# Low part of the split weights in the first two FFN output groups: negated by the scalar engine and completed by an accumulating DMA from the gpsimd queue

A Trainium2 kernel in raw Bass, reviewed for correctness before it was run.

## The reference

~~~python
import jax, jax.numpy as jnp
from jax import lax
import numpy as np
D_MODEL = 1024
BATCH = 1
SEQ = 512
DEPTH = 1
DEC_BATCH = 8
DEC_SEQ = 8
PAST_LEN = 4096
PAGE_SIZE = 128
D_CONV = D_MODEL // 2
CONV_W = 31
N_HEADS = 4
HEAD_DIM = D_MODEL // N_HEADS
D_MLSTM = N_HEADS * HEAD_DIM
D_FF = -(-8 * D_MODEL // (3 * 256)) * 256
CHUNK = 64
EPS = 1e-6
D_IN = 2 * D_CONV + 4 * D_MLSTM + 2 * N_HEADS + 2 * D_MODEL
kernel_name = "hybrid_conformer_mlstm_decode_step"
def _split_points():
    sizes = [D_CONV, D_CONV, D_MLSTM, D_MLSTM, D_MLSTM, D_MLSTM, N_HEADS, N_HEADS, D_MODEL, D_MODEL]
    pts, acc = [], 0
    for s in sizes[:-1]:
        acc += s
        pts.append(acc)
    return pts
def _rmsnorm(x, g):
    xf = x.astype(jnp.float32)
    y = xf * lax.rsqrt(jnp.mean(xf * xf, axis=-1, keepdims=True) + EPS)
    return (y * g.astype(jnp.float32)).astype(x.dtype)
def _layernorm(x, g, b):
    xf = x.astype(jnp.float32)
    mu = jnp.mean(xf, axis=-1, keepdims=True)
    var = jnp.mean(jnp.square(xf - mu), axis=-1, keepdims=True)
    y = (xf - mu) * lax.rsqrt(var + EPS)
    return (y * g.astype(jnp.float32) + b.astype(jnp.float32)).astype(x.dtype)
def _causal_depthwise(buf, a, w, b):
    full = jnp.concatenate([buf.astype(a.dtype), a], axis=1)
    y = lax.conv_general_dilated(full, w[:, None, :].astype(a.dtype), window_strides=(1,),
                                 padding='VALID', dimension_numbers=('NWC', 'WIO', 'NWC'),
                                 feature_group_count=a.shape[-1])
    return y + b.astype(a.dtype), full[:, -(CONV_W - 1):]
def _mlstm_chunkwise(q, k, v, log_i, log_f, C0, n0, m0):
    B, H, T, Dh = q.shape
    L = CHUNK if T >= CHUNK else T
    nc = -(-T // L)
    pad = nc * L - T
    q = jnp.pad(q, ((0, 0), (0, 0), (0, pad), (0, 0)))
    k = jnp.pad(k, ((0, 0), (0, 0), (0, pad), (0, 0)))
    v = jnp.pad(v, ((0, 0), (0, 0), (0, pad), (0, 0)))
    log_i = jnp.pad(log_i, ((0, 0), (0, 0), (0, pad)), constant_values=-jnp.inf)
    log_f = jnp.pad(log_f, ((0, 0), (0, 0), (0, pad)))
    def to_chunks(t):
        t = t.reshape((B, H, nc, L) + t.shape[3:])
        return jnp.moveaxis(t, 2, 0)
    xs = (to_chunks(q), to_chunks(k), to_chunks(v), to_chunks(log_i), to_chunks(log_f))
    causal = jnp.tril(jnp.ones((L, L), dtype=bool))
    def step(carry, inp):
        C, n, m = carry
        qc, kc, vc, li, lf = inp
        bcum = jnp.cumsum(lf, axis=-1)
        D = bcum[..., :, None] - bcum[..., None, :] + li[..., None, :]
        D = jnp.where(causal, D, -jnp.inf)
        inter = bcum + m[..., None]
        m_t = jnp.maximum(inter, jnp.max(D, axis=-1))
        w_intra = jnp.exp(D - m_t[..., None])
        w_inter = jnp.exp(inter - m_t)
        s = jnp.einsum('bhjd,bhsd->bhjs', qc, kc) * w_intra
        num = (jnp.einsum('bhjs,bhsd->bhjd', s, vc)
               + w_inter[..., None] * jnp.einsum('bhvk,bhjk->bhjv', C, qc))
        nq = jnp.sum(s, axis=-1) + w_inter * jnp.einsum('bhk,bhjk->bhj', n, qc)
        h = num / jnp.maximum(jnp.abs(nq), jnp.exp(-m_t))[..., None]
        m_new = m_t[..., -1]
        w_s = jnp.exp(bcum[..., -1:] - bcum + li - m_new[..., None])
        decay = jnp.exp(bcum[..., -1] + m - m_new)
        C_new = decay[..., None, None] * C + jnp.einsum('bhs,bhsv,bhsk->bhvk', w_s, vc, kc)
        n_new = decay[..., None] * n + jnp.einsum('bhs,bhsk->bhk', w_s, kc)
        return (C_new, n_new, m_new), h
    init = (C0.astype(jnp.float32), n0.astype(jnp.float32), m0.astype(jnp.float32))
    (C1, n1, m1), hs = lax.scan(step, init, xs)
    hs = jnp.moveaxis(hs, 0, 2).reshape(B, H, nc * L, Dh)[:, :, :T]
    return hs, C1, n1, m1
def _layer(x, conv_buf, C0, n0, m0, g_mix, w_in, b_in, w_dw, b_dw, g_cn, b_cn, w_co,
           g_mn, w_o, g_fn, w_fi, w_fo):
    B, T, _ = x.shape
    h = _rmsnorm(x, g_mix)
    proj = h @ w_in + b_in
    cv, cg, q, k, v, og, ig, fg, ga, gb = jnp.split(proj, _split_points(), axis=-1)
    a = cv * jax.nn.sigmoid(cg)
    c, new_buf = _causal_depthwise(conv_buf, a, w_dw, b_dw)
    c = jax.nn.silu(_layernorm(c, g_cn, b_cn))
    conv_out = c @ w_co
    def heads(t):
        return t.reshape(B, T, N_HEADS, HEAD_DIM).transpose(0, 2, 1, 3).astype(jnp.float32)
    qh = heads(q)
    kh = heads(k) * (HEAD_DIM ** -0.5)
    vh = heads(v)
    log_i = ig.astype(jnp.float32).transpose(0, 2, 1)
    log_f = jax.nn.log_sigmoid(fg.astype(jnp.float32)).transpose(0, 2, 1)
    hm, C1, n1, m1 = _mlstm_chunkwise(qh, kh, vh, log_i, log_f, C0, n0, m0)
    mu = jnp.mean(hm, axis=-1, keepdims=True)
    var = jnp.mean(jnp.square(hm - mu), axis=-1, keepdims=True)
    hm = (hm - mu) * lax.rsqrt(var + EPS)
    hm = hm.transpose(0, 2, 1, 3).reshape(B, T, D_MLSTM) * g_mn.astype(jnp.float32)
    mlstm_out = (jax.nn.sigmoid(og.astype(jnp.float32)) * hm).astype(x.dtype)
    merged = jax.nn.sigmoid(ga) * conv_out + jax.nn.sigmoid(gb) * mlstm_out
    x = x + merged @ w_o
    h2 = _rmsnorm(x, g_fn)
    gt, up = jnp.split(h2 @ w_fi, 2, axis=-1)
    x = x + (jax.nn.silu(gt) * up) @ w_fo
    return (x, new_buf, C1.astype(C0.dtype), n1.astype(n0.dtype), m1.astype(m0.dtype))
def _trunk(x, conv_bufs, Cs, ns, ms, g_mix_norm, w_in, b_in, w_dwconv, b_dwconv, g_conv_norm,
           b_conv_norm, w_conv_out, g_mlstm_norm, w_out, g_ffn_norm, w_ffn_in, w_ffn_out, g_final):
    bufs, C_list, n_list, m_list = [], [], [], []
    for l in range(DEPTH):
        x, nb, C1, n1, m1 = _layer(x, conv_bufs[l], Cs[l], ns[l], ms[l], g_mix_norm[l], w_in[l], b_in[l],
                                   w_dwconv[l], b_dwconv[l], g_conv_norm[l], b_conv_norm[l],
                                   w_conv_out[l], g_mlstm_norm[l], w_out[l], g_ffn_norm[l],
                                   w_ffn_in[l], w_ffn_out[l])
        bufs.append(nb)
        C_list.append(C1)
        n_list.append(n1)
        m_list.append(m1)
    y = _rmsnorm(x, g_final)
    return y, jnp.stack(bufs), jnp.stack(C_list), jnp.stack(n_list), jnp.stack(m_list)
def setup_inputs(seed: int = 0) -> dict:
    key = jax.random.key(seed)
    ks = jax.random.split(key, 24)
    f32 = jnp.float32
    nrm = lambda k, shape, s: jax.random.normal(k, shape, f32) * s
    f_off = 2 * D_CONV + 4 * D_MLSTM + N_HEADS
    b_in = nrm(ks[5], (DEPTH, D_IN), 0.02)
    b_in = b_in.at[:, f_off:f_off + N_HEADS].add(3.0)
    return {
        "x_prompt": nrm(ks[0], (BATCH, SEQ, D_MODEL), 1.0),
        "x_sample": nrm(ks[1], (DEC_BATCH, DEC_SEQ, D_MODEL), 1.0),
        "cache_conv": nrm(ks[2], (DEPTH, DEC_BATCH, CONV_W - 1, D_CONV), 0.5),
        "state_mlstm_C": nrm(ks[3], (DEPTH, DEC_BATCH, N_HEADS, HEAD_DIM, HEAD_DIM), 0.05),
        "state_mlstm_n": nrm(ks[4], (DEPTH, DEC_BATCH, N_HEADS, HEAD_DIM), 0.1),
        "state_mlstm_m": nrm(ks[6], (DEPTH, DEC_BATCH, N_HEADS), 0.5),
        "g_mix_norm": 1.0 + nrm(ks[7], (DEPTH, D_MODEL), 0.02),
        "w_in": nrm(ks[8], (DEPTH, D_MODEL, D_IN), D_MODEL ** -0.5),
        "b_in": b_in,
        "w_dwconv": nrm(ks[9], (DEPTH, CONV_W, D_CONV), CONV_W ** -0.5),
        "b_dwconv": nrm(ks[10], (DEPTH, D_CONV), 0.02),
        "g_conv_norm": 1.0 + nrm(ks[11], (DEPTH, D_CONV), 0.02),
        "b_conv_norm": nrm(ks[12], (DEPTH, D_CONV), 0.02),
        "w_conv_out": nrm(ks[13], (DEPTH, D_CONV, D_MODEL), D_CONV ** -0.5),
        "g_mlstm_norm": 1.0 + nrm(ks[14], (DEPTH, D_MLSTM), 0.02),
        "w_out": nrm(ks[15], (DEPTH, D_MODEL, D_MODEL), D_MODEL ** -0.5),
        "g_ffn_norm": 1.0 + nrm(ks[16], (DEPTH, D_MODEL), 0.02),
        "w_ffn_in": nrm(ks[17], (DEPTH, D_MODEL, 2 * D_FF), D_MODEL ** -0.5),
        "w_ffn_out": nrm(ks[18], (DEPTH, D_FF, D_MODEL), D_FF ** -0.5),
        "g_final": 1.0 + nrm(ks[19], (D_MODEL,), 0.02),
    }
def reference(x_prompt, x_sample, cache_conv, state_mlstm_C, state_mlstm_n, state_mlstm_m,
              g_mix_norm, w_in, b_in, w_dwconv, b_dwconv, g_conv_norm, b_conv_norm, w_conv_out,
              g_mlstm_norm, w_out, g_ffn_norm, w_ffn_in, w_ffn_out, g_final):
    Bp = x_prompt.shape[0]
    conv0 = jnp.zeros((DEPTH, Bp, CONV_W - 1, D_CONV), x_prompt.dtype)
    C0 = jnp.zeros((DEPTH, Bp, N_HEADS, HEAD_DIM, HEAD_DIM), state_mlstm_C.dtype)
    n0 = jnp.zeros((DEPTH, Bp, N_HEADS, HEAD_DIM), state_mlstm_n.dtype)
    m0 = jnp.zeros((DEPTH, Bp, N_HEADS), state_mlstm_m.dtype)
    y_prompt, conv_p, C_p, n_p, m_p = _trunk(
        x_prompt, conv0, C0, n0, m0, g_mix_norm, w_in, b_in, w_dwconv, b_dwconv, g_conv_norm,
        b_conv_norm, w_conv_out, g_mlstm_norm, w_out, g_ffn_norm, w_ffn_in, w_ffn_out, g_final)
    y_sample, conv_s, C_s, n_s, m_s = _trunk(
        x_sample, cache_conv, state_mlstm_C, state_mlstm_n, state_mlstm_m, g_mix_norm, w_in, b_in,
        w_dwconv, b_dwconv, g_conv_norm, b_conv_norm, w_conv_out, g_mlstm_norm, w_out, g_ffn_norm,
        w_ffn_in, w_ffn_out, g_final)
    return (y_prompt, y_sample, conv_p, C_p, n_p, m_p, conv_s, C_s, n_s, m_s)
_drawn_inputs = setup_inputs
def setup_inputs(seed=0):
    import zlib
    import numpy as np
    out = dict(_drawn_inputs(seed))
    spreads = {}
    factors = {'b_dwconv': 4.055,
     'g_conv_norm': 6.853,
     'b_conv_norm': 8.0,
     'g_mlstm_norm': 8.0,
     'g_ffn_norm': 4.145,
     'g_final': 2.835}
    for name, (base, spread) in spreads.items():
        noise = np.random.default_rng([zlib.crc32(name.encode()), seed]).standard_normal(out[name].shape)
        drawn = base * np.exp(spread * noise) if base else spread * noise
        out[name] = __import__('jax').numpy.asarray(drawn.astype(out[name].dtype))
    for name, factor in factors.items():
        out[name] = (out[name] * factor).astype(out[name].dtype)
    return out
~~~

## The kernel before

This version passed the check below.

Parts that the change does not touch are left out, as marked.

~~~python
from contextlib import ExitStack
import numpy as np
import concourse.bass as bass
from concourse import mybir
F32 = mybir.dt.float32
F32R = mybir.dt.float32r
ALU = mybir.AluOpType
ACT = mybir.ActivationFunctionType
P = 128
D = 1024
KT = D // P
TP, TS = 512, 64
T = TP + TS
HALF = T // 2
SB, SL = 8, 8
SG = SB // 2
GT = SG * SL
RING = 3
NH, HD = 4, 256
VE = HD + 1
NB = TP // P
DC = 512
CT = DC // P
CW = 31
PAST = CW - 1
FF = 2816
FT = FF // P
GROUPS = (8, 8, 6)
EPS = 1e-6
BIG = 1e30
U_A = 0
N_A = 2 * CT
U_B = U_A + N_A
PER_HEAD = 10
U_GA = U_B + NH * PER_HEAD
U_CO = U_GA + KT
N_CO = KT // 2
U_O = U_CO + N_CO
U_FF = U_O + KT
U_E, U_F, Q_E = [], [], []
# ... lines 41 to 47 left out
NU = _u
V_BIAS = 0
V_GMIX = U_CO
V_GFFN = V_GMIX + KT
V_GFIN = V_GFFN + KT
V_GMN = V_GFIN + KT
V_GCN = V_GMN + KT
V_BCN = V_GCN + CT
V_BDW = V_BCN + CT
V_WDW = V_BDW + CT
NV = V_WDW + CT * CW
I_G = 0
I_EM = 5
I_WS = 10
I_OFF = 15
I_WI = 21
NI = 22
OFF = {}
# ... lines 66 to 68 left out
S_USE, T_USE, I_USE, K_USE, PV_USE, CP_USE, CS_USE, N_USE, HT_USE = 0, 5, 10, 11, 13, 18, 20, 28, 29
USES = 32
READER = ["dve"] * 5 + ["act"] * (5 + 1 + 2 + 5 + 2) + ["dve"] * (8 + 1 + 3)
ACT_USES, DVE_USES = READER.count("act"), READER.count("dve")
W_OFF = [0, 512, 896, 1152, 1280]
W_COLS = 1280 + TS
Y_POOL = 3
SQ1 = KT // 2 + 1
START = 1
C_B = START + N_A // 2
C_GA = C_B + NH * PER_HEAD // 2
C_CO = C_GA + KT // 2
C_O = C_CO + N_CO // 2
# ... lines 82 to 84 left out
C_E, C_F = [], []
# ... lines 86 to 91 left out
POOL_SET = 17
DVE_HEAD_STEPS = 89
CONV_TAPS = (4, 5, 5, 5, 4, 4, 2, 2, 0, 0)
# ... lines 95 to 107 left out
def build(nc, xT, vecs, gate_w, gate_b, cache, w_cgcv, w_head, w_ga, w_co, w_o, w_fi, w_fo0, w_fo1, w_fo2,
          st_c, st_n, st_m, y, conv_p, conv_s, cn_p, m_p, c_s, n_s, m_s):
    with ExitStack() as ctx:
# ... lines 111 to 116 left out
        def sem(name):
            return ctx.enter_context(nc.semaphore(name))
# ... lines 119 to 208 left out
        kvn_lo = nc.alloc_sbuf_tensor_at("kvn_lo", [P, 5, 2 * HD + 2], F32R, offset=kvn_base)
        assert W_OFF[NB] <= RING * 2 * HD and NB * (VE + 1) <= RING * 2 * HD
        kv_hi = nc.alloc_sbuf_tensor_at("kv_hi", [P, 2 * HD], F32R, offset=hf_base)
        kv_lo = nc.alloc_sbuf_tensor_at("kv_lo", [P, 2 * HD], F32R, offset=hf_base + 4 * 2 * HD)
# ... lines 213 to 223 left out
        hid_lo = sb("hid_lo", [8, T], F32R)
        assert place[0] <= head_base + 2 * CT * T * 4
        ps = ctx.enter_context(nc.psum_tensor("ps", [P, 8, 512], F32))
        def slot(s):
            return ps[:, 2 * s:2 * s + 2, 0:HALF]
        def bank(k):
            return ps[:, 4 + k % 4, :]
        def halves(t, j):
            if isinstance(j, int):
                return t[:, j, :].rearrange("p (b n) -> p b n", b=2)
            return t[:, bass.ds(j, 1), :].rearrange("p o (b n) -> p (o b) n", b=2)
        def flat(t):
            return t[:, :].rearrange("p (b n) -> p b n", b=2)
        def row(t, j):
            if isinstance(j, int):
                return t[:, j, :]
            return t[:, bass.ds(j, 1), :].rearrange("p o n -> p (o n)")
        def vcol(c, parts=P):
            return vec[0:parts, c:c + 1] if isinstance(c, int) else vec[0:parts, bass.ds(c, 1)]
        x_loaded = [sem(f"x_loaded{k}") for k in range(KT)]
        vec_loaded = sem("vec_loaded")
        gw_loaded = sem("gw_loaded")
        gb_loaded = sem("gb_loaded")
        m0_loaded = sem("m0_loaded")
        cache_loaded = sem("cache_loaded")
        n_loaded = sem("n_loaded")
        cs_loaded = sem("cs_loaded")
        raw_loaded = [sem(f"raw_loaded{s}") for s in range(2)]
        consts_ready = sem("consts_ready")
        masks_ready = sem("masks_ready")
        head_bufs_set = sem("head_bufs_set")
        hi_ready = sem("hi_ready")
        lo_ready = sem("lo_ready")
        unit_done = sem("unit_done")
        slot_read = [sem(f"slot_read{s}") for s in range(4)]
        sq_ready = sem("sq_ready")
        sq_added = sem("sq_added")
        sq_added_odd = sem("sq_added_odd")
        sum_done = sem("sum_done")
        xghi_ready = sem("xg_hi_ready")
        xglo_ready = sem("xg_lo_ready")
        hf_ready = sem("hf_ready")
        hhi_ready = sem("h_hi_ready")
        hlo_ready = sem("h_lo_ready")
        h2lo_ready = sem("ffn_input_lo_ready")
        sig_ready = sem("sigmoid_ready")
        a_ready = sem("a_ready")
        gstat_hi = sem("gstat_hi_ready")
        gstat_lo = sem("gstat_lo_ready")
        gates_done = sem("gates_done")
        gt_ready = sem("gt_ready")
        fabs_ready = sem("fabs_ready")
        ln_ready = sem("ln_ready")
        mrow_ready = sem("mrow_ready")
        exps_in = sem("exp_rows_ready")
        exps_out = sem("exps_done")
        turned = sem("cols_turned")
        negm_spread = sem("negm_spread")
        mdiag_ready = sem("mdiag_ready")
        w_ready = sem("w_ready")
        qm_ready = sem("qm_ready")
        gb_used = sem("gb_used")
        attn_ready = sem("attn_ready")
        act_read = sem("bank_read_by_act")
        dve_read = sem("bank_read_by_dve")
        wv_ready = sem("wv_ready")
        place_ready = sem("placement_ready")
# ... lines 291 to 333 left out
        def _(sp):
            for s in (slot_read[0], slot_read[1], act_read, dve_read, gb_used, hidlo_ready, cp_free):
                sp.sem_inc(s, START)
            sp.dma_start(vec[:, :], vecs).then_inc(vec_loaded, 16)
            sp.dma_start(gw[:, :, :], gate_w).then_inc(gw_loaded, 16)
            for k in range(KT):
                sp.dma_start(x[:, k, :], xT[:, k, :]).then_inc(x_loaded[k], 16)
                if k == 0:
                    sp.dma_start(raw[:, 0, :], w_cgcv[0]).then_inc(raw_loaded[0], 16)
            sp.dma_start(raw[:, 1, :], w_cgcv[1]).then_inc(raw_loaded[1], 16)
            sp.dma_start(gb[:, :], gate_b).then_inc(gb_loaded, 16)
            sp.dma_start(m0[:, :], st_m).then_inc(m0_loaded, 16)
            sp.dma_start(a_s[:, :, :, 0:PAST], cache).then_inc(cache_loaded, 16)
            sp.dma_start(nst[:, :, :, :], st_n).then_inc(n_loaded, 16)
            def loads(base, w, count, cols=KT * P, first=0):
                with sp.Fori(first, count // 2) as i:
                    for s in range(2):
                        sp.wait_ge(lo_ready, i * 2 + (base + s - 1))
                        sp.dma_start(raw[:, s, 0:cols], w[bass.ds(i * 2 + s, 1)].rearrange("o p n -> (o p) n"))\
                          .then_inc(raw_loaded[s], 16)
            loads(U_A, w_cgcv, N_A, first=1)
# ... lines 355 to 357 left out
            for c in range(N_CO):
                sp.wait_ge(lo_ready, U_CO + c - 1)
                sp.dma_start(raw[:, c % 2, :], w_co[c]).then_inc(raw_loaded[c % 2], 16)
                for k in range(2 * c, 2 * c + 2):
                    sp.dma_start(x[:, k, :], xT[:, k, :]).then_inc(x_reloaded, 16)
            loads(U_O, w_o, KT)
            for g, w in enumerate((w_fo0, w_fo1, w_fo2)):
                loads(U_E[g], w_fi[2 * Q_E[g]:2 * (Q_E[g] + GROUPS[g])], 2 * GROUPS[g])
                loads(U_F[g], w, KT, GROUPS[g] * P)
            for n in range(KT - Y_POOL):
                sp.wait_ge(y_ready, n + 1)
# ... lines 369 to 374 left out
        def _(pool):
# ... lines 376 to 399 left out
            steps.on(pool.affine_select(out=ident[:, :], in_=ident[:, :], compare_op=ALU.not_equal, fill=1.0,
                                        base=0, pattern=[[-1, P]], channel_multiplier=1))
            steps.on(pool.affine_select(out=cmask[:, :], in_=cmask[:, :], compare_op=ALU.is_ge, fill=-BIG,
                                        base=0, pattern=[[1, P]], channel_multiplier=-1))
            steps.on(pool.affine_select(out=smask[:, :], in_=smask[:, :], compare_op=ALU.is_ge, fill=-BIG,
                                        base=0, pattern=[[1, TS]], channel_multiplier=-1))
            steps.on(pool.affine_select(out=onehot[:, :], in_=onehot[:, :], compare_op=ALU.is_ge, fill=0.0,
                                        base=0, pattern=[[-SL, SB]], channel_multiplier=1))
            steps.on(pool.affine_select(out=sel[:, :, :], in_=sel[:, :, :], compare_op=ALU.is_equal, fill=0.0,
                                        base=0, pattern=[[-1, NH], [0, P]], channel_multiplier=1))
            steps.settle()
            sm = smask[:, :].rearrange("p (b j) -> p b j", b=SB)
            pool.affine_select(out=sm, in_=sm, compare_op=ALU.is_ge, fill=-BIG,
                               base=0, pattern=[[-SL, SB], [0, SL]], channel_multiplier=1).then_inc(masks_ready, 1)
            pool.affine_select(out=onehot[:, :], in_=onehot[:, :], compare_op=ALU.is_ge, fill=0.0,
                               base=SL - 1, pattern=[[SL, SB]], channel_multiplier=-1).then_inc(masks_ready, 1)
            for k in range(KT):
                pool.wait_ge(hhi_ready, k + 1)
# ... lines 418 to 436 left out
            def states(h, last=False):
# ... lines 438 to 448 left out
                pool.wait_ge(act_read, h * ACT_USES + (START + ACT_USES))
                pool.dma_start(cn_p[bass.ds(h, 1)].rearrange("o p k v -> (o p) k v"), cp[:, :, :])\
                    .then_inc(cp_stored, 16)
                pool.wait_ge(dve_read, h * DVE_USES + (START + 13))
                pool.dma_start(c_s[bass.ds(h, 1)].rearrange("o p b k v -> (o p) b k v"), cs[:, :, :, :])\
                    .then_inc(cs_stored, 16)
                pool.wait_ge(cs_stored, h * 16 + 16)
                pool.wait_ge(cp_stored, h * 16 + 16)
                pool.sem_inc(cp_free, 1)
                if not last:
                    pool.dma_start(cs[:, :, :, :], st_c[bass.ds(h + 1, 1)].rearrange("o p b k v -> (o p) b k v"))\
                        .then_inc(cs_loaded, 16)
            with pool.Fori(0, NH - 1) as h:
                states(h)
            states(NH - 1, last=True)
            pool.wait_ge(dve_read, START + NH * DVE_USES)
            pool.dma_start(n_s, nnew[:, :, :, :]).then_inc(out_stored, 16)
            for j in range(CT):
                pool.wait_ge(chi_ready, j + 1)
                pool.tensor_tensor(c_lo[:, j, :], conv[:, j, :], c_hi[:, j, :].bitcast(F32), ALU.subtract)\
                    .then_inc(clo_ready, 1)
            pool.wait_ge(cp_stored, 16 * NH)
            pool.wait_ge(out_stored, 16 * 5)
            with pool.Fori(0, KT) as j:
                pool.wait_ge(mhi_ready, j + 1)
                pool.tensor_tensor(row(m_lo, j), row(merged, j), row(m_hi, j).bitcast(F32), ALU.subtract)\
                    .then_inc(mlo_ready, 1)
            pool.wait_ge(rs_ready, 3)
            for g, n in enumerate(GROUPS):
                with pool.Fori(0, n // 2) as i:
                    for s in range(2):
                        pool.wait_ge(slot_read[2 * s + 1], i + (C_E[g][2 * s + 1] + 1))
                        pool.tensor_tensor(hf[:, s, :], hf[:, s, :], rs[:, :], ALU.mult).then_inc(hid_ready, 1)
                        pool.wait_ge(hidhi_ready, i * 2 + (Q_E[g] + s + 1))
                        pool.tensor_tensor(row(hid_lo, i * 2 + s), hf[:, s, :], row(hid_hi, i * 2 + s).bitcast(F32),
                                           ALU.subtract).then_inc(hidlo_ready, 1)
            pool.wait_ge(xfin_ready, KT)
            for b in range(2):
                pool.wait_ge(rs_ready, 4 + b)
                for k in range(Y_POOL):
                    at = slice(b * HALF, (b + 1) * HALF)
                    ins = pool.tensor_tensor(x[:, k, at], x[:, k, at], rs[:, at], ALU.mult)
                    if b:
                        ins.then_inc(y_pool_ready, 1)
                    else:
                        steps.on(ins)
        @block.scalar
        def _(act):
            steps = Tally(act, act_step)
            def split_hi(pair, s, first=False):
                act.wait_ge(raw_loaded[s], pair * 16 + 16)
                if not first:
                    act.wait_ge(unit_done, pair * 2 + (s - 1))
                act.activation(w_hi[:, s, :], raw[:, s, :], ACT.Copy).then_inc(hi_ready, 1)
            act.wait_ge(consts_ready, 3)
            steps.on(act.activation(warm[:, :], eps[:, :], ACT.Copy))
            act.wait_ge(vec_loaded, 16)
            for k in range(KT):
                act.wait_ge(x_loaded[k], 16)
                act.activation(xg_hi[:, k, :], x[:, k, :], ACT.Copy, scale=vcol(V_GMIX + k)).then_inc(xghi_ready, 1)
                if k >= 2:
                    act.wait_ge(sq_added_odd if k % 2 else sq_added, k // 2)
                act.activation(tmp[:, k % 2, :], x[:, k, :], ACT.Square).then_inc(sq_ready, 1)
                if k == 1:
                    split_hi(0, 0, True)
                if k == 0:
                    act.wait_ge(gw_loaded, 16)
                    act.wait_ge(pool_step, 1)
                    for g in range(2):
                        act.activation(gstat[:, :, 64 * g:64 * g + NH], gw[:, :, NH * g:NH * g + NH], ACT.Copy)\
                            .then_inc(gstat_hi, 1)
            split_hi(0, 1, True)
# ... lines 521 to 523 left out
            def norm_hi(k):
                act.wait_ge(hf_ready, k + 1)
                act.activation(h_hi[:, k, :], hf[:, k % 2, :], ACT.Copy).then_inc(hhi_ready, 1)
            def conv_gate(pair):
                act.wait_ge(slot_read[0], pair + START + 1)
# ... lines 529 to 533 left out
            for g in range(2):
                act.activation(gt[:, g, :].rearrange("p (b n) -> p b n", b=2),
                               ps[64 * g + 32:64 * g + 32 + NH, 4:6, 0:HALF], ACT.Copy).then_inc(gt_ready, 1)
            split_hi(1, 0)
            conv_gate(0)
            split_hi(1, 1)
            act.wait_ge(fabs_ready, 1)
            steps.on(act.activation(ft[:, :], ft[:, :], ACT.Exp, scale=-1.0))
            steps.settle()
            act.activation(ft[:, :], ft[:, :], ACT.Ln, bias=1.0).then_inc(ln_ready, 1)
# ... lines 544 to 546 left out
            act.wait_ge(mrow_ready, 1)
            act.activation(rows[:, I_EM * P:I_EM * P + T], mrow[:, :], ACT.Exp, scale=-1.0).then_inc(exps_out, 1)
            split_hi(3, 0)
            act.wait_ge(exps_in, 1)
# ... lines 551 to 563 left out
            def keep_negm(h):
                act.wait_ge(negm_spread, h + 1)
                act.activation(halves(negm, h), slot(3 - h % 2), ACT.Copy).then_inc(slot_read[3 - h % 2], 1)
            keep_negm(0)
            split_hi(4, 1)
# ... lines 569 to 576 left out
            act.wait_ge(slot_read[1], C_B)
            with act.Fori(0, NH) as h:
                def hi_of(j):
                    split_hi(h * (PER_HEAD // 2) + (U_B + j + 2) // 2, j % 2)
# ... lines 581 to 587 left out
                def gcol(item, parts=P):
                    return cols[0:parts, item, bass.ds(h, 1)]
                for s in range(NB):
                    act.activation(wts[:, W_OFF[s]:W_OFF[s] + P], mdiag[:, s, :], ACT.Exp, bias=gcol(I_G + s))\
                        .then_inc(w_ready, 1)
                    for t in range(s + 1, NB):
                        o = W_OFF[s] + (t - s) * P
                        act.activation(wts[:, o:o + P], negm[:, bass.ds(h, 1), t * P:t * P + P]
                                       .rearrange("p o n -> p (o n)"), ACT.Exp,
                                       bias=gcol(OFF[s, t])).then_inc(w_ready, 1)
# ... lines 598 to 603 left out
                def old_hi(b):
                    if b >= RING:
                        act.wait_ge(old_used, h * SB + (b - RING + 1))
                    act.activation(cs_hi[:, b % RING, :], cs[:, b, :, :].rearrange("p k v -> p (k v)"), ACT.Copy)\
                        .then_inc(cshi_ready, 1)
                act.wait_ge(cs_loaded, h * 16 + 16)
                for b in range(RING):
                    old_hi(b)
                for i in range(5):
                    use(T_USE + i)
                    n = P if i < NB else TS
                    act.activation(kvn[0:n, i, 0:2 * HD], bank(T_USE + i)[0:n, :], ACT.Copy).then_inc(act_read, 1)
                for b in range(RING, SB):
                    old_hi(b)
                use(I_USE)
                act.activation(inter_lo[0:TS, :], bank(I_USE)[TS:P, 0:HD], ACT.Copy)
                act.activation(inter[0:TS, :], bank(I_USE)[0:TS, 0:HD + SB], ACT.Copy).then_inc(act_read, 1)
                for g in range(2):
                    use(K_USE + g)
                    act.activation(stk[0:3 * GT, g, :], bank(K_USE + g)[0:3 * GT, :], ACT.Copy).then_inc(act_read, 1)
                act.wait_ge(dve_read, h * DVE_USES + (START + 5))
                act.activation(w2_hi[:, :], wts[:, 0:W_OFF[NB]], ACT.Copy).then_inc(pvhi_ready, 1)
                act.wait_ge(act_read, h * ACT_USES + (START + 5))
                act.activation(v_hi[:, :, :], kvn[:, 0:NB, HD:2 * HD + 2], ACT.Copy).then_inc(pvhi_ready, 1)
                for j in range(6, 8):
                    hi_of(j)
# ... lines 630 to 632 left out
                for i in range(5):
                    use(PV_USE + i)
                    n = P if i < NB else TS
                    act.activation(num[0:n, i, :], bank(PV_USE + i)[0:n, 0:VE], ACT.Copy).then_inc(act_read, 1)
                act.wait_ge(cp_free, h + START)
                for k in range(2):
                    use(CP_USE + k)
                    act.activation(cp[:, k, :], bank(CP_USE + k)[:, 0:VE], ACT.Copy).then_inc(act_read, 1)
                act.wait_ge(hvar_ready, h + 1)
                act.activation(small[:, 2, :], small[:, 1, :], ACT.Sqrt, bias=eps[:, :]).then_inc(hdev_ready, 1)
# ... lines 643 to 665 left out
            for j in range(CT):
                if j == CT // 2:
                    ga_unit(2, 0)
                act.wait_ge(cnorm_ready, j + 1)
                act.activation(conv[:, j, :], conv[:, j, :], ACT.Silu, bias=vcol(V_BCN + j), scale=vcol(V_GCN + j))\
                    .then_inc(csilu_ready, 1)
                act.wait_ge(csilu_ready, j + 1)
                act.activation(c_hi[:, j, :], conv[:, j, :], ACT.Copy).then_inc(chi_ready, 1)
            for i, s in ((2, 1), (3, 0), (3, 1)):
                ga_unit(i, s)
            act.wait_ge(out_stored, 16 * 5)
            act.wait_ge(cp_stored, 16 * NH)
            act.wait_ge(cs_stored, 16 * NH)
            with act.Fori(0, N_CO // 2) as i:
                for p in range(2):
                    for o in range(2):
                        j = i * 4 + (2 * p + o)
                        act.wait_ge(m_ready, j + 1)
                        act.activation(row(m_hi, j), row(merged, j), ACT.Copy).then_inc(mhi_ready, 1)
                        if o == 0:
                            split_hi(i + (U_CO + 2) // 2, p)
            def squares(i, base, contents, sq_base, last=False):
                for s in range(2):
                    act.wait_ge(slot_read[s], i + (contents + 1))
                    act.wait_ge(sq_added, i * 2 + (sq_base + s - 1))
                    act.activation(tmp[:, s, :], row(x, i * 2 + s), ACT.Square).then_inc(sq_ready, 1)
                    if base == U_O:
                        act.activation(row(h_hi, i * 2 + s), row(x, i * 2 + s), ACT.Copy,
                                       scale=vcol(i * 2 + (V_GFFN + s))).then_inc(hhi_ready, 1)
                    if not last:
                        split_hi(i + (base + 2) // 2, s)
                    if base != U_O:
                        act.activation(row(x, i * 2 + s), row(x, i * 2 + s), ACT.Copy,
                                       scale=vcol(i * 2 + (V_GFIN + s))).then_inc(xfin_ready, 1)
            with act.Fori(0, KT // 2) as i:
                squares(i, U_O, C_O, SQ1)
            deviation(2, sum_done, 2)
            for g, n in enumerate(GROUPS):
                with act.Fori(0, n // 2) as i:
                    for p in range(2):
                        split_hi(i * 2 + (U_E[g] // 2 + p + 1), 0)
                        act.wait_ge(slot_read[2 * p], i + (C_E[g][2 * p] + 1))
                        act.activation(tmp[:, p, :], tmp[:, p, :], ACT.Silu).then_inc(silu_ready, 1)
                        split_hi(i * 2 + (U_E[g] // 2 + p + 1), 1)
                        act.wait_ge(hid_ready, i * 2 + (Q_E[g] + p + 1))
                        act.activation(row(hid_hi, i * 2 + p), hf[:, p, :], ACT.Copy).then_inc(hidhi_ready, 1)
                if g < len(GROUPS) - 1:
                    with act.Fori(0, KT // 2) as i:
                        for s in range(2):
                            split_hi(i + (U_F[g] + 2) // 2, s)
            with act.Fori(0, KT // 2 - 1) as i:
                squares(i, U_F[-1], C_F[-1], SQ1 + KT)
            squares(KT // 2 - 1, U_F[-1], C_F[-1], SQ1 + KT, last=True)
            deviation(2, sum_done, 3)
        @block.tensor
        def _(pe):
            def unit(u, s, w, occupied, hi, lo, nkt, ready=None):
                pe.wait_ge(lo_ready, u + 1)
                pe.wait_ge(slot_read[s], occupied)
                for k in range(nkt):
                    if ready is not None:
                        ready(k)
                    for wt, parts in ((w_hi, (hi, lo)), (w_lo, (hi,))):
                        for src in parts:
                            for b in range(2):
                                last = pe.matmul(ps[:, 2 * s + b, 0:HALF], wt[:, w, k * P:k * P + P],
                                                 src[:, k, b * HALF:b * HALF + HALF],
                                                 start=(k == 0 and wt is w_hi and src is hi),
                                                 stop=(k == nkt - 1 and wt is w_lo))
                last.then_inc(unit_done, 1)
            def mean(s, weights, src, done):
                for b in range(2):
                    last = pe.matmul(ps[:, 2 * s + b, 0:HALF], weights[:, :], src[:, b * HALF:b * HALF + HALF],
                                     start=True, stop=True)
                last.then_inc(done, 1)
            pe.wait_ge(gstat_hi, 2)
            pe.wait_ge(gstat_lo, 2)
            def gate_tile(k):
                pe.wait_ge(xglo_ready, k + 1)
                for src in (xg_hi, xg_lo):
                    for b in range(2):
                        last = pe.matmul(ps[:, 4 + b, 0:HALF], gstat[:, k, :], src[:, k, b * HALF:b * HALF + HALF],
                                         start=(k == 0 and src is xg_hi), stop=(k == KT - 1 and src is xg_lo))
                if k == KT - 1:
                    last.then_inc(gates_done, 1)
            gate_tile(0)
            gate_tile(1)
            def beside_first_unit(k):
                if k + 2 < KT:
                    gate_tile(k + 2)
                elif k == KT - 1:
                    pe.wait_ge(consts_ready, 2)
                    pe.wait_ge(sq_added, SQ1)
                    mean(3, mean_d, acc, sum_done)
            unit(0, 0, 0, START, xg_hi, xg_lo, KT, ready=beside_first_unit)
            unit(1, 1, 1, START, xg_hi, xg_lo, KT)
            with pe.Fori(1, N_A // 2 - 1) as i:
                for s in range(2):
                    unit(i * 2 + s, s, s, i + START, xg_hi, xg_lo, KT)
# ... lines 765 to 782 left out
            pe.wait_ge(hlo_ready, KT)
            with pe.Fori(0, NH) as h:
                def head_unit(j, beside=None):
                    unit(h * PER_HEAD + (U_B + j), j % 2, j % 2, h * (PER_HEAD // 2) + (C_B + j // 2), h_hi, h_lo, KT,
                         ready=beside)
                def use(k):
                    samples = (S_USE + 4, T_USE + 4, PV_USE + 4, HT_USE + 2)
                    if k + 1 in samples and k >= 3:
                        read(k - 3)
                    if k in samples:
                        return
                    if k == 0:
                        pe.wait_ge(act_read, h * ACT_USES + START)
                        pe.wait_ge(dve_read, h * DVE_USES + START)
                    elif k >= 4:
                        read(k - 4)
                def read(k):
# ... lines 800 to 916 left out
            with pe.Fori(2, KT // 2) as i:
                for s in range(2):
                    ga_unit(i, s)
            def two_units(base, count_before, hi, lo, nkt, ready_sem, ready_base):
                with pe.Fori(0, KT // 2) as i:
                    for s in range(2):
# ... lines 923 to 925 left out
            with pe.Fori(0, N_CO // 2) as i:
                for p in range(2):
                    pe.wait_ge(lo_ready, i * 2 + (U_CO + p + 1))
                    for o in range(2):
                        s = 2 * p + o
# ... lines 931 to 960 left out
        def _(dve):
            steps = Tally(dve, dve_step)
            def split_lo(u, s):
                dve.wait_ge(hi_ready, u + 1)
                dve.tensor_tensor(w_lo[:, s, :], raw[:, s, :], w_hi[:, s, :].bitcast(F32), ALU.subtract)\
                    .then_inc(lo_ready, 1)
            def add_square(k):
                dve.wait_ge(sq_ready, k + 1)
# ... lines 969 to 1128 left out
            with dve.Fori(0, NH) as h:
# ... lines 1130 to 1221 left out
                for i in range(5):
                    steps.on(dve.bn_stats(stats[:, i, :], num[:, i, 0:HD]))
                em = cols[:, I_EM:I_EM + 5, bass.ds(h, 1)].rearrange("p i o -> p (i o)")
                steps.settle()
                steps.on(dve.scalar_tensor_tensor(small[:, 0, :], num[:, :, HD], -1.0, num[:, :, HD],
# ... lines 1227 to 1237 left out
                for b in range(SB):
                    use(CS_USE + b)
                    c = cs[:, b, :, :].rearrange("p k v -> p (k v)")
                    dve.scalar_tensor_tensor(c, c, dec[:, bass.ds(h, 1), b:b + 1].rearrange("p o b -> p (o b)"),
                                             bank(CS_USE + b), ALU.mult, ALU.add).then_inc(dve_read, 1)
                use(N_USE)
                nn = nnew[:, bass.ds(h, 1), :, :].rearrange("p o k b -> p (o k b)")
                dve.tensor_tensor(nn, nn, bank(N_USE)[:, 0:2 * SB], ALU.add).then_inc(dve_read, 1)
                dve.wait_ge(hdev_ready, h + 1)
# ... lines 1247 to 1284 left out
            dve.wait_ge(cdev_ready, CT)
            dve.sem_inc(slot_read[2], 1)
            dve.wait_ge(csq_ready, 1)
            dve.tensor_copy(acc[:, :], tmp[:, 0, :]).then_inc(csq_added, 1)
# ... lines 1289 to 1297 left out
                dve.tensor_tensor(conv[:, j, :], conv[:, j, :], rs[:, :], ALU.mult).then_inc(cnorm_ready, 1)
            split_lo(U_GA + 5, 1)
            with dve.Fori(2, KT // 2) as i:
                for s in range(2):
                    split_lo(i * 2 + (U_GA + s + 2), s)
            dve.wait_ge(dve_read, START + NH * DVE_USES)
            dve.wait_ge(slot_read[0], C_CO)
            dve.wait_ge(slot_read[1], C_CO)
            with dve.Fori(0, N_CO // 2) as i:
                for p in range(2):
                    for o in range(2):
                        s, j = 2 * p + o, i * 4 + (2 * p + o)
                        dve.wait_ge(unit_done if o else co_first, i * 2 + ((U_CO if o else 0) + p + 1))
                        g = halves(ga, j)
                        dve.tensor_tensor(g, slot(s), g, ALU.mult).then_inc(slot_read[s], 1)
                        dve.wait_ge(slot_read[s], i + ((C_CO, C_CO, C2_CO, C3_CO)[s] + 1))
                        m = row(merged, j)
                        dve.tensor_tensor(m, m, row(ga, j), ALU.add).then_inc(m_ready, 1)
                    split_lo(i * 2 + (U_CO + p + 2), p)
            def add_units(i, base, contents, sq_base=None, last=False):
                for s in range(2):
                    dve.wait_ge(unit_done, i * 2 + (base + s + 1))
                    xs = halves(x, i * 2 + s)
                    dve.tensor_tensor(xs, slot(s), xs, ALU.add).then_inc(slot_read[s], 1)
                    if sq_base is not None:
                        dve.wait_ge(sq_ready, i * 2 + (sq_base + s + 1))
                        dve.wait_ge(sq_added, i * 2 + (sq_base - KT + SQ1 + s))
                        dve.tensor_tensor(acc[:, :], acc[:, :], tmp[:, s, :], ALU.add).then_inc(sq_added, 1)
                    if base == U_O:
                        dve.wait_ge(hhi_ready, i * 2 + (KT + s + 1))
                        dve.scalar_tensor_tensor(row(h_lo, i * 2 + s), row(x, i * 2 + s), vcol(i * 2 + (V_GFFN + s)),
                                                 row(h_hi, i * 2 + s).bitcast(F32), ALU.mult, ALU.subtract)\
                            .then_inc(h2lo_ready, 1)
                    if not last:
                        split_lo(i * 2 + (base + s + 2), s)
            dve.wait_ge(x_reloaded, 16 * KT)
            dve.wait_ge(cstat_done, 2)
            dve.memset(acc[:, :], 0.0).then_inc(acc_zero, 1)
            dve.wait_ge(acc_zero, 1)
            with dve.Fori(0, KT // 2) as i:
                add_units(i, U_O, C_O, KT)
            def hidden(g, i, p):
                split_lo(i * 4 + (U_E[g] + 2 * p + 2), 0)
                if g == 0 and p == 0 and isinstance(i, int):
                    rstd(2, C2_NORM + 1, 3)
                    dve.wait_ge(rs_ready, 3)
                dve.wait_ge(unit_done, i * 4 + (U_E[g] + 2 * p + 1))
                dve.tensor_tensor(halves(tmp, p), slot(2 * p), flat(rs), ALU.mult).then_inc(slot_read[2 * p], 1)
                dve.wait_ge(silu_ready, i * 2 + (Q_E[g] + p + 1))
                dve.wait_ge(hidlo_ready, i * 2 + (START + Q_E[g]))
                dve.wait_ge(unit_done, i * 4 + (U_E[g] + 2 * p + 2))
                dve.tensor_tensor(halves(hf, p), slot(2 * p + 1), halves(tmp, p), ALU.mult)\
                    .then_inc(slot_read[2 * p + 1], 1)
                split_lo(i * 4 + (U_E[g] + 2 * p + 3), 1)
            for g, n in enumerate(GROUPS):
                if g == 0:
                    for p in range(2):
                        hidden(0, 0, p)
                    dve.memset(acc[:, :], 0.0).then_inc(acc_zero, 1)
                    dve.wait_ge(acc_zero, 2)
                with dve.Fori(1 if g == 0 else 0, n // 2) as i:
                    for p in range(2):
                        hidden(g, i, p)
                if g < len(GROUPS) - 1:
                    with dve.Fori(0, KT // 2) as i:
                        add_units(i, U_F[g], C_F[g])
            with dve.Fori(0, KT // 2 - 1) as i:
                add_units(i, U_F[-1], C_F[-1], 2 * KT)
            add_units(KT // 2 - 1, U_F[-1], C_F[-1], 2 * KT, last=True)
            dve.wait_ge(slot_read[2], C2_END + 1)
            for b in range(2):
# ... lines 1369 to 1374 left out
def kernel(**inputs):
    import concourse.bacc as bacc
    from concourse.bass_utils import run_bass_kernel_spmd
    a = {k: np.asarray(v) for k, v in inputs.items()}
# ... lines 1379 to 1384 left out
    sizes = [DC, DC] + [NH * HD] * 4 + [NH, NH, D, D]
    at = np.cumsum([0] + sizes)
    cut = [slice(int(at[i]), int(at[i + 1])) for i in range(len(sizes))]
    wb = {n: blocks(w_in[:, cut[i]]) for n, i in zip("cv cg q k v og ga gb".split(), (0, 1, 2, 3, 4, 5, 8, 9))}
    bb = {n: b_in[cut[i]].reshape(-1, P) for n, i in zip("cv cg q k v og ga gb".split(), (0, 1, 2, 3, 4, 5, 8, 9))}
# ... lines 1390 to 1402 left out
    ins = {
# ... lines 1404 to 1412 left out
        "w_o": blocks(a["w_out"][0]),
        "w_fi": pairs(wfi[:FT], wfi[FT:]),
        "w_fo0": blocks(wfo[rows_of[0]:rows_of[1]]),
        "w_fo1": blocks(wfo[rows_of[1]:rows_of[2]]),
        "w_fo2": blocks(wfo[rows_of[2]:rows_of[3]]),
        "st_c": a["state_mlstm_C"][0].reshape(SB, NH, HD, 2, P).transpose(1, 4, 0, 3, 2),
# ... lines 1419 to 1427 left out
    args = [nc.dram_tensor(k, v.shape, F32, kind="ExternalInput").ap() for k, v in ins.items()]
    args += [nc.dram_tensor(f"{k}_out", v, F32, kind="ExternalOutput").ap() for k, v in outs.items()]
# ... lines 1430 to 1444 left out
~~~

## The change

Each fp32 weight block is split into a rounded high part `w_hi` and a remainder `w_lo`, and until now the vector engine computed every remainder. For the eight blocks prepared during each of the first two FFN output passes, the scalar engine now writes the negated rounded weights into `w_lo`. A gpsimd DMA with `accum_op=ALU.add` then adds the unrounded block, from `raw` in group 0 and straight from DRAM in group 1. This takes 16 full-width subtractions off the vector engine while keeping `lo_ready` as the single progress counter for the matmuls and the loads.

~~~diff
--- before.py
+++ after.py
@@ -253,8 +253,10 @@
         masks_ready = sem("masks_ready")
         head_bufs_set = sem("head_bufs_set")
         hi_ready = sem("hi_ready")
         lo_ready = sem("lo_ready")
+        neg_ready = sem("negated_hi_ready")
+        lo_landed = sem("lo_landed")
         unit_done = sem("unit_done")
         slot_read = [sem(f"slot_read{s}") for s in range(4)]
         sq_ready = sem("sq_ready")
         sq_added = sem("sq_added")
@@ -481,8 +483,23 @@
                         pool.tensor_tensor(hf[:, s, :], hf[:, s, :], rs[:, :], ALU.mult).then_inc(hid_ready, 1)
                         pool.wait_ge(hidhi_ready, i * 2 + (Q_E[g] + s + 1))
                         pool.tensor_tensor(row(hid_lo, i * 2 + s), hf[:, s, :], row(hid_hi, i * 2 + s).bitcast(F32),
                                            ALU.subtract).then_inc(hidlo_ready, 1)
+                def add_raw(at, s, of):
+                    pool.wait_ge(neg_ready, at + (s + 1))
+                    pool.dma_start(w_lo[:, s, :], of, accum_op=ALU.add).then_inc(lo_landed, 16)
+                    pool.wait_ge(lo_landed, at * 16 + (16 * s + 16))
+                    pool.sem_inc(lo_ready, 1)
+                if g == 0:
+                    with pool.Fori(0, KT // 2) as i:
+                        for s in range(2):
+                            add_raw(i * 2, s, raw[:, s, :])
+                elif g == 1:
+                    with pool.Fori(0, KT // 2 - 1) as i:
+                        for s in range(2):
+                            add_raw(i * 2 + KT, s, w_fo1[bass.ds(i * 2 + (s + 2), 1)].rearrange("o p n -> (o p) n"))
+                    for s in range(2):
+                        add_raw(2 * KT - 2, s, w_fi[2 * Q_E[2] + s])
             pool.wait_ge(xfin_ready, KT)
             for b in range(2):
                 pool.wait_ge(rs_ready, 4 + b)
                 for k in range(Y_POOL):
@@ -712,8 +729,9 @@
                 if g < len(GROUPS) - 1:
                     with act.Fori(0, KT // 2) as i:
                         for s in range(2):
                             split_hi(i + (U_F[g] + 2) // 2, s)
+                            act.activation(w_lo[:, s, :], raw[:, s, :], ACT.Copy, scale=-1.0).then_inc(neg_ready, 1)
             with act.Fori(0, KT // 2 - 1) as i:
                 squares(i, U_F[-1], C_F[-1], SQ1 + KT)
             squares(KT // 2 - 1, U_F[-1], C_F[-1], SQ1 + KT, last=True)
             deviation(2, sum_done, 3)
@@ -1327,9 +1345,9 @@
                         dve.wait_ge(hhi_ready, i * 2 + (KT + s + 1))
                         dve.scalar_tensor_tensor(row(h_lo, i * 2 + s), row(x, i * 2 + s), vcol(i * 2 + (V_GFFN + s)),
                                                  row(h_hi, i * 2 + s).bitcast(F32), ALU.mult, ALU.subtract)\
                             .then_inc(h2lo_ready, 1)
-                    if not last:
+                    if not last and base not in U_F[:2]:
                         split_lo(i * 2 + (base + s + 2), s)
             dve.wait_ge(x_reloaded, 16 * KT)
             dve.wait_ge(cstat_done, 2)
             dve.memset(acc[:, :], 0.0).then_inc(acc_zero, 1)
~~~

## The check

The check is the build for the chip, then a run in the instruction-level simulator with its race detector on. The run must end, and the outputs must be finite and agree with the reference within bounds. The ways it can end:

A. it passes
B. a data race: two accesses to the same memory (SBUF, PSUM or DRAM) that nothing orders, a PSUM bank conflict among them
C. a semaphore race: a wait that different increments can meet, or an increment or clear that is not ordered with a wait and can change what the wait sees
D. deadlock or hang: instructions wait on each other for ever, whether the build finds the cycle, the simulator stops, or the run times out
E. NaN or inf turns up in an output or on the way
F. wrong values: finite, but they differ from the reference by more than the check allows
G. a read of memory that was never written or still holds another tile's data, or an access out of bounds
H. the build refuses the kernel: no space, an operand or instruction that the hardware rules do not allow, or a check of the builder such as low-precision accumulation
I. the chip stops the program with an error

## The review, before the run

Unit numbers below assume that the omitted lines lay the units out consecutively: U_E = 68, 92, 116 and U_F = 84, 108, 128. Unit u uses buffer u % 2.

**Arithmetic.** `act.activation(w_lo[:, s, :], raw[:, s, :], ACT.Copy, scale=-1.0)` negates `raw`, not `w_hi`. The operands of `split_lo` suggest `w_lo` is F32R like `w_hi`. The write then rounds to −hi, and adding `raw` leaves raw − hi. This is safe given symmetric rounding.

**DMA legality.** Accumulation and casting to a float32r destination both belong to the gpsimd path, as the Trainium skill's DMA page states, and that queue issues this DMA. Doing both in one transfer is the remaining doubt for the build.

**Indices.** Scalar splits units U_F+2 to U_F+9, which are 86..93 and 110..117. Pool handles eight per group. Group 1 reads `w_fo1` rows 2..7, then `w_fi[32]` and `w_fi[33]`, which match. DVE skips exactly these through `base not in U_F[:2]`. Widths are 1024 columns in both groups.

**Counts.** `neg_ready` reaches 16 and Pool waits for 1..16. `lo_landed` reaches 256 with one DMA in flight, and each wait is for the full count. Each unit still adds one to `lo_ready`.

**Buffers.**
- ACT's write of `w_lo[s]` follows `act.wait_ge(unit_done, pair * 2 + (s - 1))`, so PE has finished unit u−2.
- The DMA follows ACT through `neg_ready`.
- SP reloads `raw[s]` only after `lo_ready` covers unit u−2, provided the count means what it says.

**Deadlock.** Pool's add loops sit between its `hid_lo` loops in the order in which the units run. No cycle found.

**Least trusted: `lo_ready` now has two producers.** Previously only DVE incremented it, so value u+1 meant that units 0..u were all ready. Now DVE supplies increments up to unit 85, Pool 86..93, DVE from 94, Pool 110..117, and DVE from 118. The handovers need an order between the engines.

*Handover 93 to 94.*
- Pool's increment for unit 93 follows its DMA into `w_lo[1]`.
- DVE's next increment is `split_lo(94, 0)` in `hidden(1, 0, 0)`. It waits only for `hi_ready` ≥ 95.
- ACT reaches that through `split_hi(47, 0)`, which needs `raw_loaded[0]` and `unit_done` ≥ 93, meaning unit 92 is finished.
- Unit 92 and SP's load of unit 94 each require `lo_ready` ≥ 93, which covers Pool's increment for unit 92 and not the one for 93.
- DVE's preceding `add_units` waits end at `unit_done` ≥ 92.

Nothing makes DVE's increment for 94 follow Pool's for 93. PE's `pe.wait_ge(lo_ready, u + 1)` for unit 93 asks for 94. It can be met by DVE while the DMA into `w_lo[1]` is in flight. SP's wait for unit 95 also asks for 94, and in group 0 that load overwrites the `raw[1]` the DMA is reading.

*Handover 85 to 86.* DVE's `split_lo(85, 1)` is its last work in `hidden(0, 3, 1)`. Pool's increment for 86 depends on ACT's split of 86. That depends on unit 84 being finished and on a load gated at `lo_ready` ≥ 85. Neither requires lo 85. PE's wait for 86 can therefore be met by either producer.

The pattern repeats at 109/110 and 117/118.

Timing probably favours the intended order. Scalar's two copies and the DMA take about five microseconds, against one unit of 48 matmuls plus another split. The values may therefore come out right, but a race detector judges ordering rather than luck. Other counters here are split by producer (`sq_added_odd`, `y_pool_ready`, `act_read`/`dve_read`), whereas this one became shared. A separate semaphore for the Pool-made units, or a DVE wait on `lo_landed` before `split_lo(94, 0)` plus a matching Pool wait at entry, would close it.

Chances: A 16%, B 6%, C 64%, D 2%, E 1%, F 3%, G 1%, H 6%, I 1%.

Forecast: C

## The result

The version failed with a semaphore race.

~~~text
SemaphoreRace: Pool (I-749) increments semaphore 121:lo_ready from 86 to 87 and is not ordered after SP (I-6977)'s wait for it >= 86, which can be met by DVE (I-6712) (incremented it to 86) and also by this update: on hardware the wait may pass after either.
~~~

## The repair

A later version passed the same check. Against the failing version:

~~~diff
--- before.py
+++ after.py
@@ -249,19 +249,19 @@
         n_loaded = sem("n_loaded")
         cs_loaded = sem("cs_loaded")
         raw_loaded = [sem(f"raw_loaded{s}") for s in range(2)]
         consts_ready = sem("consts_ready")
         masks_ready = sem("masks_ready")
         head_bufs_set = sem("head_bufs_set")
         hi_ready = sem("hi_ready")
         lo_ready = sem("lo_ready")
         neg_ready = sem("negated_hi_ready")
-        lo_landed = sem("lo_landed")
+        lo_landed = [sem(f"lo_landed{s}") for s in range(2)]
         unit_done = sem("unit_done")
         slot_read = [sem(f"slot_read{s}") for s in range(4)]
         sq_ready = sem("sq_ready")
         sq_added = sem("sq_added")
         sq_added_odd = sem("sq_added_odd")
         sum_done = sem("sum_done")
         xghi_ready = sem("xg_hi_ready")
         xglo_ready = sem("xg_lo_ready")
         hf_ready = sem("hf_ready")
@@ -480,31 +480,26 @@
                 with pool.Fori(0, n // 2) as i:
                     for s in range(2):
                         pool.wait_ge(slot_read[2 * s + 1], i + (C_E[g][2 * s + 1] + 1))
                         pool.tensor_tensor(hf[:, s, :], hf[:, s, :], rs[:, :], ALU.mult).then_inc(hid_ready, 1)
                         pool.wait_ge(hidhi_ready, i * 2 + (Q_E[g] + s + 1))
                         pool.tensor_tensor(row(hid_lo, i * 2 + s), hf[:, s, :], row(hid_hi, i * 2 + s).bitcast(F32),
                                            ALU.subtract).then_inc(hidlo_ready, 1)
                 def add_raw(at, s, of):
                     pool.wait_ge(neg_ready, at + (s + 1))
-                    pool.dma_start(w_lo[:, s, :], of, accum_op=ALU.add).then_inc(lo_landed, 16)
-                    pool.wait_ge(lo_landed, at * 16 + (16 * s + 16))
-                    pool.sem_inc(lo_ready, 1)
-                if g == 0:
-                    with pool.Fori(0, KT // 2) as i:
-                        for s in range(2):
-                            add_raw(i * 2, s, raw[:, s, :])
-                elif g == 1:
-                    with pool.Fori(0, KT // 2 - 1) as i:
-                        for s in range(2):
-                            add_raw(i * 2 + KT, s, w_fo1[bass.ds(i * 2 + (s + 2), 1)].rearrange("o p n -> (o p) n"))
-                    for s in range(2):
-                        add_raw(2 * KT - 2, s, w_fi[2 * Q_E[2] + s])
+                    pool.dma_start(w_lo[:, s, :], of, accum_op=ALU.add).then_inc(lo_landed[s], 16)
+                for n in range(KT if g < 2 else 0):
+                    beyond = n + 2 - KT
+                    if g == 0:
+                        of = raw[:, n % 2, :]
+                    else:
+                        of = w_fo1[n + 2] if beyond < 0 else w_fi[2 * Q_E[2] + beyond]
+                    add_raw(g * KT + n - n % 2, n % 2, of)
             pool.wait_ge(xfin_ready, KT)
             for b in range(2):
                 pool.wait_ge(rs_ready, 4 + b)
                 for k in range(Y_POOL):
                     at = slice(b * HALF, (b + 1) * HALF)
                     ins = pool.tensor_tensor(x[:, k, at], x[:, k, at], rs[:, at], ALU.mult)
                     if b:
                         ins.then_inc(y_pool_ready, 1)
                     else:
@@ -1340,19 +1335,23 @@
                     if sq_base is not None:
                         dve.wait_ge(sq_ready, i * 2 + (sq_base + s + 1))
                         dve.wait_ge(sq_added, i * 2 + (sq_base - KT + SQ1 + s))
                         dve.tensor_tensor(acc[:, :], acc[:, :], tmp[:, s, :], ALU.add).then_inc(sq_added, 1)
                     if base == U_O:
                         dve.wait_ge(hhi_ready, i * 2 + (KT + s + 1))
                         dve.scalar_tensor_tensor(row(h_lo, i * 2 + s), row(x, i * 2 + s), vcol(i * 2 + (V_GFFN + s)),
                                                  row(h_hi, i * 2 + s).bitcast(F32), ALU.mult, ALU.subtract)\
                             .then_inc(h2lo_ready, 1)
-                    if not last and base not in U_F[:2]:
+                    if base in U_F[:2]:
+                        dve.wait_ge(lo_landed[s], i * 16 + (8 * KT * U_F.index(base) + 16))
+                        dve.wait_ge(lo_ready, i * 2 + (base + s + 2))
+                        dve.sem_inc(lo_ready, 1)
+                    elif not last:
                         split_lo(i * 2 + (base + s + 2), s)
             dve.wait_ge(x_reloaded, 16 * KT)
             dve.wait_ge(cstat_done, 2)
             dve.memset(acc[:, :], 0.0).then_inc(acc_zero, 1)
             dve.wait_ge(acc_zero, 1)
             with dve.Fori(0, KT // 2) as i:
                 add_units(i, U_O, C_O, KT)
             def hidden(g, i, p):
                 split_lo(i * 4 + (U_E[g] + 2 * p + 2), 0)
~~~

## Which parts matter

Each of these was run through the same check:

- the repair without its part at lines 1349 to 1349 (from `if not last and base not in U_F[:2]:`) of the failing version: deadlocked ("DeadlockException: Deadlock detected! / simulate(): machine quiescent with 5 timeline(s) still parked — deadlock: /   core 0 I-4170: parked on SemWait { wait: SyncWait { sync_type: semaphore, id: 121, ant_name: Some("lo_ready"), wait_mode: sem_ge_reg, wait_value: None, wait_reg: Some("PE_tmp_4166") }, receive_overhead_ns: 12 }")

## Why

**The fault.** Before the change only DVE incremented `lo_ready`, through `split_lo`. Its increments fell in unit order, so the value u+1 meant that units 0..u all had their low part. The change adds a second producer, `pool.sem_inc(lo_ready, 1)` in `add_raw`. It removes DVE's increments for the same units with `if not last and base not in U_F[:2]:`. Nothing orders the two producers where one hands over to the other.

**The numbers.** The constants give U_FF = 68. With U_E[0] = 68 and eight pairs of units, U_F[0] = 84. The message's value of 86 agrees with this layout.

- DVE's last increment of the first phase is `split_lo(85, 1)` in `hidden(0, 3, 1)`. It takes the counter from 85 to 86.
- Pool's first increment, for unit 86, is the reported "from 86 to 87".
- SP waits for `i * 2 + (base + s - 1)`. With base 84 the value 86 is i = 1, s = 1, the load of unit 87 into `raw[1]`. That load must follow DVE's read of `raw[1]` for unit 85.

**Why Pool is unordered.** Pool's increment needs `neg_ready` ≥ 1. ACT gives that after `split_hi(43, 0)`, which needs the load of unit 86 (gated at `lo_ready` ≥ 85) and `unit_done` ≥ 85, meaning unit 84 is finished. Unit 84 itself asks for `lo_ready` ≥ 85. Nothing on this path requires DVE's increment to 86, or SP's wait for it. Were Pool first, its increment would be the one that lifts the counter to 86, and SP's wait would pass with unit 85 not yet split. This is what the message says.

**What removes it.** Two edits work together:

- Pool loses its `sem_inc` and its wait on `lo_landed`; after its `neg_ready` wait it issues each DMA and goes on.
- DVE becomes the sole producer again: `dve.wait_ge(lo_landed[s], ...)`, then `dve.wait_ge(lo_ready, i * 2 + (base + s + 2))`, then `dve.sem_inc(lo_ready, 1)`.

Each group issues four DMAs per buffer, which is 64 = 8·KT counts, so the landing waits match. The second wait holds the increment for unit 86 until `split_lo(85, 1)` has completed. This is a cure: `lo_ready` again counts units in order.

**The run of parts.** Without the replaced branch at line 1349 the kernel deadlocks. Pool no longer increments and DVE still skips these units, so by count `lo_ready` stops at 86. PE's `pe.wait_ge(lo_ready, u + 1)` for unit 86 needs 87. On DVE, `add_units` at i = 1, s = 0 waits for `unit_done` ≥ 87, which is the end of unit 86. DVE's next increment of `lo_ready` stands after that, in `split_lo(94, 0)`. So PE waits for DVE and DVE waits for PE. The message confirms a PE wait on `lo_ready` but prints no value. The run shows that the DVE branch is necessary once Pool's increment is gone.

**The other lines.** Two `lo_landed` semaphores are called for once Pool stops waiting between DMAs, because two can then be in flight. The Trainium skill's page "DMA: Bandwidth & Descriptors" asks for one semaphore per in-flight slot. The failing code kept one in flight and did not need this. Turning Pool's `Fori` loops into a Python loop leaves the units and sources the same and does not address the race.

**Not settled.** The tool reported only the handover 85/86. By the same reasoning 93/94, 109/110 and 117/118 are unordered too, but no message shows them. The repair without DVE's self-wait, and the repair with one shared `lo_landed`, were not run.

## On a chip

It could do harm: if Pool's increment came first, SP could load unit 87 over `raw[1]` before DVE had split unit 85, and PE could use a stale `w_lo[1]`. At the reported handover this needs DVE to be slower in one subtraction than a chain of Pool, ACT, PE and DMA work, so it is unlikely there; at 93/94 the margin looks smaller, by estimate. This rests on the code and the tool's "on hardware the wait may pass after either"; no chip run is shown.

## The review in hindsight

The review was right in letter and cause. The deciding step was to treat `lo_ready` as a counter whose meaning depends on one producer, "`lo_ready` now has two producers", and then to trace what each side waits for at a handover. For 85/86 it found that Pool's increment depends on unit 84 and a load gated at 85, and wrote "Neither requires lo 85." That is the reported race. It named PE's wait for 86 there, while the tool named SP's wait for the same value.

It has one real flaw, in its suggested fix: "a DVE wait on `lo_landed` before `split_lo(94, 0)` plus a matching Pool wait at entry, would close it." `pool.sem_inc(lo_ready, 1)` comes after Pool's own wait on `lo_landed`. A DVE wait on `lo_landed` therefore orders DVE behind the data but not behind that increment. DVE could still raise the counter first, and the same kind of semaphore race could be reported (not run). The repair that passed moved the increment to DVE instead.

Its doubt about accumulating into a float32r destination is answered by the repaired version, which keeps that DMA and passes.

## What to carry to other kernels

When work moves to another engine, look for a progress semaphore that the old engine alone used to increment. If both now increment it, check at every handover that the new producer's first increment waits for the old one's last, and the reverse. In the repair of this kernel one engine is the only incrementer, and before each moved increment it waits both on a separate completion semaphore and on the counter's own previous value, so that its earlier engine instruction has completed. Once several DMAs may be in flight, give each slot its own completion semaphore, and move increments rather than just delete them: the partial repair deadlocked.
